# A change to a kernel

A Trainium2 kernel in raw Bass. Each change is traced through the code before it is run; then its result is given, and at the end why.

## The inputs

From the reference program:

~~~python
D_MODEL = 1024
BATCH = 1
SEQ = 1024
DEPTH = 1
D_MIX = D_MODEL
D_POOL = D_MIX // 2
POOL_WINDOWS = (2, 4, 8, 16)
N_POOL_GROUPS = len(POOL_WINDOWS)
POOL_GROUP = D_POOL // N_POOL_GROUPS
HEAD_DIM = 64
D_ATTN = D_MIX - D_POOL
N_HEADS = D_ATTN // HEAD_DIM
N_KV_HEADS = 2
GQA_GROUP = N_HEADS // N_KV_HEADS
D_KV = N_KV_HEADS * HEAD_DIM
WINDOW = 128
BLOCK = 128
IN_WIDTHS = (D_POOL, D_POOL, D_ATTN, D_KV, D_KV, D_ATTN)
D_IN = sum(IN_WIDTHS)
EPS = 1e-6
NEG_INF = -1e30
CHUNK = 64
Q_BLOCK = 128
H_FOX = 8
H_CHK = 8
W_FOX = H_FOX * HEAD_DIM
W_CHK = H_CHK * HEAD_DIM
LEFT_CHUNKS = 8
MAX_REL = 128
N_REL = 2 * MAX_REL + 1
N_BRANCH = 2
D_FF = 4 * D_MODEL
NEG = -1e30
N_IN = 3 * W_FOX + H_FOX + 3 * W_CHK + N_BRANCH * D_MODEL
SPLITS = tuple(np.cumsum([W_FOX, W_FOX, W_FOX, H_FOX, W_CHK, W_CHK, W_CHK]).tolist())
_drawn_inputs = setup_inputs
def setup_inputs(seed=0):
    out = dict(first_inputs(seed))
    for name, value in second_inputs(seed + 1).items():
        if name != "x":
            out[name + "_2"] = value
    return out
def setup_inputs(seed=0):
    import zlib
    import numpy as np
    out = dict(_drawn_inputs(seed))
    spreads = {}
    factors = {'attn_sinks': 5.432,
     'norm1_2': 8.0,
     'rel_bias_2': 3.264,
     'norm2_2': 3.597,
     'final_norm_2': 2.673}
    for name, (base, spread) in spreads.items():
        noise = np.random.default_rng([zlib.crc32(name.encode()), seed]).standard_normal(out[name].shape)
        drawn = base * np.exp(spread * noise) if base else spread * noise
        out[name] = __import__('jax').numpy.asarray(drawn.astype(out[name].dtype))
    for name, factor in factors.items():
        out[name] = (out[name] * factor).astype(out[name].dtype)
    return out
~~~

## The kernel

This version passes the check below. Parts that the changes do not touch are left out, as marked.

~~~python
from contextlib import ExitStack
import concourse.bass as bass
from concourse import mybir
ALU = mybir.AluOpType
ACT = mybir.ActivationFunctionType
F32 = mybir.dt.float32
F32R = mybir.dt.float32r
BF16 = mybir.dt.bfloat16
P = 128
S = 1024
D = 1024
NB = S // P
KT = D // P
HALF = 512
HD = 64
NH = 8
EPS = 1e-6
BIG = 1e30
# ... lines 19 to 27 left out
G_FORGET = 34
G_HEADS2 = 35
# ... lines 30 to 36 stand in the diff
HI_ELSEWHERE = 17
C_POOL, C_PGATE, C_Q, C_K, C_V, C_AGATE = 0, 512, 1024, 1536, 1664, 1792
C_QA, C_KA, C_VA, C_F, C_QC, C_KC, C_VC, C_GA, C_GB = 0, 512, 1024, 1536, 1544, 2056, 2568, 3080, 4104
# ... lines 40 to 43 left out
PAIRS = 4
# ... lines 45 to 58 left out
VALUES_PAIR, MIX_PAIR = (0, 2, 0, 0), (0, 2, 2, 2)
# ... lines 60 to 65 left out
ROOT_BANK = {1: 5, 2: 7}
SINK = 2 * P
# ... lines 68 to 74 left out
    out, first = [], 0
# ... lines 76 to 86 left out
def score_at(nk):
    parts = score_parts(nk)
    return HALF - parts[0] if len(parts) == 2 else 0
# ... lines 90 to 95 stand in the diff
    def done(self, ins):
        ins.then_inc(self.sem, 1)
        self.n += 1
    def wait(self):
        self.eng.wait_ge(self.sem, self.at + self.n)
    def loop(self, times, per, body):
        start = self.at + self.n
        with self.eng.Fori(0, times) as i:
            self.at, self.n = start + i * per, 0
            body(i)
            assert self.n == per, (self.n, per)
        self.at, self.n = start + times * per, 0
def build(nc, x, w_in, pool_w, pool_scale, attn_sinks, w_out, norm_pre, norm_post, norm1_2, w_in_2,
# ... lines 109 to 113 left out
    x1_store = nc.dram_tensor("x1_store", (P, KT, S), F32, kind="Internal").ap()
    base = (nc.sbuf_base + 31) // 32 * 32
    KB = 1024
    used = {"top": base}
    def place(name, shape, dtype, offset):
        return nc.alloc_sbuf_tensor_at(name, shape, dtype, offset=offset)
# ... lines 120 to 127 left out
    w_base = used["top"]
    w_hi = keep("w_hi", [P, 2, 4, P], F32R)
    w_lo = keep("w_lo", [P, 2, 4, P], F32R)
    h_hi = keep("h_hi", [P, KT, S], F32R)
    h_lo = keep("h_lo", [P, KT, S], F32R)
    rstd = keep("rstd", [P, S], F32)
    ident = keep("ident", [P, P], F32)
    ones = keep("ones", [P, P], F32R)
    rms = keep("rms", [P, 4, NB], F32)
    mean_w = keep("mean_w", [P, 1], F32)
    ident_b = keep("ident_b", [P, P], BF16)
    causal_b = keep("causal_b", [P, P], BF16)
    gains = keep("gains", [P, 5, KT], F32)
# ... lines 141 to 154 left out
    X = place("X", [P, KT, S], F32, X0)
    O0 = X0 + 32 * KB
    O = place("O", [P, KT, S], F32, O0)
    T0 = O0 + 32 * KB
    def t_at(name, shape, dtype, kib):
        return place(name, shape, dtype, T0 + int(kib * KB))
    sq = t_at("sq", [P, 2, S], F32, 40)
    sumsq = t_at("sumsq", [P, S], F32, 48)
    diag = [t_at("diag_hi", [P, S], F32R, 40), t_at("diag_lo", [P, S], F32R, 44)]
# ... lines 164 to 197 left out
    RAW_SET, HI_SET, LO_SET = (raw, raw_b), (w_hi, w_hi_b), (w_lo, w_lo_b)
# ... lines 199 to 203 left out
    o_hi = place("o_hi", [P, KT, S], F32R, X0)
    o_lo = place("o_lo", [P, KT, S], F32R, O0)
# ... lines 206 to 215 stand in the diff
        return ap.bitcast(F32)
    with ExitStack() as ctx:
        ps = ctx.enter_context(nc.psum_tensor("ps", [P, 8, HALF], F32))
        def pair(n):
            return ps[:, 2 * n:2 * n + 2, :].rearrange("p b n -> p (b n)")
        def bank(n, cols=HALF):
            return ps[:, n, 0:cols]
        def sem(name):
            return ctx.enter_context(nc.semaphore(name))
# ... lines 225 to 231 left out
        weights_split = sem("weights_split")
        halves_done = sem("halves_done")
        pairs_free = sem("pairs_free")
# ... lines 235 to 238 left out
        operand_ready = sem("operand_ready")
        squared = sem("squared")
        summed = sem("summed")
        mean_done = sem("mean_done")
        root_made = sem("root_made")
        diag_made = sem("diag_made")
        spread_done = sem("spread_done")
        rstd_ready = sem("rstd_ready")
# ... lines 247 to 280 left out
        x1_loaded = [sem(f"x1_loaded{k}") for k in range(KT)]
# ... lines 282 to 286 left out
        rel_stored = sem("rel_stored")
        band_stored = sem("band_stored")
# ... lines 289 to 296 stand in the diff
        y_turned = sem("y_turned")
        y_made = [sem("y_made0"), sem("y_made1")]
        out_stored = [sem(f"out_stored{n}") for n in range(4)]
        block = ctx.enter_context(nc.Block())
        w_in_v = w_in.rearrange("(k p) n -> p k n", p=P)
        w_in2_v = w_in_2.rearrange("(k p) n -> p k n", p=P)
        w_out_v = w_out.rearrange("(k p) n -> p k n", p=P)
        w_out2_v = w_out_2.rearrange("(k p) n -> p k n", p=P)
# ... lines 305 to 311 stand in the diff
                if before is not None:
                    sp.wait_ge(weights_split, before - 1)
                    sp.sem_inc(slots_begun)
                sp.dma_start(raw[:, slot], src).then_inc(raw_loaded[slot], 16)
            def chunk(g, w, col, w_second=None, first=False):
                if not isinstance(col, int):
                    col = sp.snap(col)
                for half in range(2):
                    if w_second is None:
                        src = w[:, 4 * half:4 * half + 4, bass.ds(col, P)]
                    else:
                        src = (w, w_second)[half][:, :, bass.ds(col, P)]
                    load(None if first else 2 * g + half, half, src)
# ... lines 325 to 341 left out
            for c in range(OUT1_CHUNKS + FQK_CHUNKS):
# ... lines 343 to 346 left out
                for half in range(2):
# ... lines 348 to 350 left out
                    sp.dma_start(RAW_SET[c % 2][:, half],
                                 w[:, 4 * half:4 * half + 4, col:col + P]).then_inc(sem_, 16)
            chunk(G_HEADS2 + 2, w_in2_v, C_VC)
            for g0, cols, j0 in ((G_HEADS2, (C_QC, C_KC, C_VC), 1), (G_HEADS2 + 12, (C_QA, C_KA, C_VA), 0)):
                with sp.Fori(j0, PAIRS) as j:
                    for n in range(3):
                        chunk(g0 + 3 * j + n, w_in2_v, cols[n] + j * P)
            with sp.Fori(0, 8) as i:
# ... lines 359 to 371 stand in the diff
            for n in range(4):
                sp.wait_ge(out_stored[n], 16 * (NB // 4))
        @block.gpsimd
        def _(pool):
            made = Count(pool, pool_made)
# ... lines 377 to 400 left out
            def chunk(g, first=False, raw_before=0, hi_before=0, slot_used=None):
                for half in range(2):
                    pool.wait_ge(raw_loaded[half], 16 * (g + 1 - raw_before))
                    if slot_used is not None:
                        pool.wait_ge(halves_done, slot_used + half)
                    elif not first:
                        pool.wait_ge(halves_done, 2 * g + half - 1)
                    pool.tensor_tensor(w_hi[:, half].rearrange("p k n -> p (k n)"),
                                       raw[:, half].rearrange("p k n -> p (k n)"),
                                       f32(ones[:, 0:1]).broadcast_to([P, 4 * P]), ALU.mult).then_inc(hi_made, 1)
                    pool.wait_ge(hi_made, 2 * g + half + 1 - hi_before)
                    pool.tensor_tensor(w_lo[:, half], raw[:, half], f32(w_hi[:, half]),
                                       ALU.subtract).then_inc(weights_split, 1)
            def chunks(g0, g1, **before):
                with pool.Fori(g0, g1) as g:
                    chunk(g, **before)
# ... lines 417 to 423 left out
            for c in range(1, OUT1_CHUNKS + FQK_CHUNKS):
                g, extra = G_OUT1 + c, c - OUT1_CHUNKS
                for half in range(2):
# ... lines 427 to 431 left out
                    else:
# ... lines 433 to 438 left out
                        elif extra < 0:
                            pool.wait_ge(halves_done, 2 * g + half - 3)
                        pool.tensor_tensor(hi.rearrange("p k n -> p (k n)"), src.rearrange("p k n -> p (k n)"),
                                           f32(ones[:, 0:1]).broadcast_to([P, 4 * P]), ALU.mult).then_inc(hi_made, 1)
# ... lines 443 to 449 stand in the diff
                half, kk = k // 4, k % 4
                if order is None:
                    order, slot = 2 * g + half, half
                else:
                    slot = order % 2
                if k == 0:
                    pe.wait_ge(pairs_free, g + 3 - dist_)
# ... lines 457 to 472 left out
            def chunk(g, to, dist_=2, **operand):
                for k in range(KT):
                    k_step(g, k, to, dist_, **operand)
            def mean_square(n):
                tokens = range(NB)
                if n in (1, 2):
                    pe.wait_ge(y_summed, KT * n)
                    tokens = range(4 * (n - 1), 4 * n)
                elif n == 3:
# ... lines 482 to 489 stand in the diff
                for part in range(2):
                    pe.wait_ge(diag_made, 2 * n + part + 1)
                    if n in (1, 2):
# ... lines 493 to 500 stand in the diff
                half, kk = k // 4, k % 4
                c = slice(n * HALF, (n + 1) * HALF)
# ... lines 503 to 699 left out
            with pe.Fori(1, 8) as i:
                g = G_GATES2 + 3 * i
                chunk(g, 0, dist_=2)
                chunk(g + 1, 1, dist_=3)
                chunk(g + 2, 2, dist_=3, hi=o_hi, lo=o_lo, split=3)
# ... lines 705 to 726 stand in the diff
                                      X[:, k, i * P:(i + 1) * P], ident[:])
                if ks[-1] == KT - 1:
# ... lines 729 to 735 stand in the diff
            for i in range(3):
                turn_result(i, [KT - 1])
# ... lines 738 to 745 left out
        def _(act):
# ... lines 747 to 757 left out
                load(fbias[:], forget_bias_2.rearrange("a h -> h a"))
                load(rel_in[:], rel_tail)
# ... lines 760 to 780 stand in the diff
                act.activation(q[a, hh], tmp[a], ACT.Copy, scale=-(HD ** -0.5)).then_inc(staged_hi, 1)
            def round_k(g, k, part, src=tmp):
                act.wait_ge(pairs_free, g + 3)
                hh, moved = part
                a = slice(0, HD) if hh == 0 else slice(HD, P)
                dst = slice(0, HD) if hh == moved else slice(HD, P)
                act.activation(k[dst, hh], src[a], ACT.Copy).then_inc(staged_hi, 1)
# ... lines 788 to 1007 left out
            act.wait_ge(halves_done, 2 * (G_OUT2 - 1))
            for k in range(KT):
# ... lines 1010 to 1035 stand in the diff
            act.wait_ge(scale_ready, 1)
            for i in range(1, NB, 2):
                act.wait_ge(y_turned, i + 1)
                if i >= 4:
                    act.wait_ge(out_stored[i % 4], 16)
                act.activation(y_out[:, i % 4], pair(Y_PAIR[i % 4]), ACT.Copy,
                               scale=rms[:, 2, i:i + 1]).then_inc(y_made[1], 1)
        @block.vector
        def _(dve):
            mine = Count(dve, own)
            def operand_lo(s, k, src, gain, hi=h_hi, lo=h_lo):
                dve.wait_ge(operand_hi, KT * s + k + 1)
                if gain is None:
                    ins = dve.tensor_tensor(lo[:, k], src[:, k], f32(hi[:, k]), ALU.subtract)
                else:
                    ins = dve.scalar_tensor_tensor(out=lo[:, k], in0=src[:, k], scalar=gains[:, gain, k:k + 1],
                                                   in1=f32(hi[:, k]), op0=ALU.mult, op1=ALU.subtract)
# ... lines 1053 to 1065 stand in the diff
                ms, root, y, t = (rms[:, c, 0:cols] for c in range(4))
                if n in ROOT_BANK:
                    ms, z, t = (ps[:, ROOT_BANK[n], 8 * c:8 * c + cols] for c in range(3))
# ... lines 1069 to 1076 left out
                    for part, col in enumerate((z, t)):
                        dve.tensor_tensor(diag[part][:, (n - 1) * HALF:n * HALF].rearrange("p (b n) -> p b n", n=P),
                                          ident[:].rearrange("p (a n) -> p a n", a=1).broadcast_to([P, cols, P]),
# ... lines 1080 to 1086 stand in the diff
                else:
                    mine.done(ins)
# ... lines 1089 to 1092 left out
                if n == 5:
                    dve.tensor_tensor(y, y, t, ALU.mult).then_inc(scale_ready, 1)
                    return
# ... lines 1096 to 1102 stand in the diff
                    if part == 0:
                        step(dve.tensor_tensor(t, y, f32(y_hi[:, 0:cols]), ALU.subtract))
            def step(ins):
                mine.done(ins)
                mine.wait()
# ... lines 1108 to 1458 left out
            gates(KT - 1)
            for k in range(KT - 1):
# ... lines 1461 to 1497 stand in the diff
            for i in range(0, NB, 2):
                dve.wait_ge(y_turned, i + 1)
                if i >= 4:
                    dve.wait_ge(out_stored[i % 4], 16)
                dve.tensor_scalar(y_out[:, i % 4], pair(Y_PAIR[i % 4]), rms[:, 2, i:i + 1], None,
                                  ALU.mult).then_inc(y_made[0], 1)
# ... lines 1504 to 1522 left out
    done = run_bass_kernel_spmd(nc, [arrays], core_ids=[0])
    return done.results[0]["out"]
~~~

## The check

Each version is built for the chip and then run in the instruction-level simulator with its race detector on. The run must end, and the outputs must be finite and agree with the reference within bounds. A version can fail by a data race, a semaphore race, a deadlock, NaN or inf, wrong values, a read of memory that it has not written, or a refusal by the build. The simulator fills memory that was never written with NaN and refuses most reads of bytes that still belong to an earlier tile.

## Change 1, to the kernel above

~~~diff
--- before.py
+++ after.py
@@ -30,7 +30,11 @@
 G_GATES2 = 59
 G_OUT2 = 83
 G_MLP = 91
-G_END = 155
+PAIRS_UP = 16
+W_SLOTS = 4
+ROWS = (0, 4, 1, 5, 2, 6, 3, 7)
+BANK_A, BANK_C, BANK_D = (4, 5), 6, 7
+N1, N2 = slice(0, 512), slice(512, 1024)
 OUT1_CHUNKS = 16
 FQK_CHUNKS = 3
 RAW_ELSEWHERE = 9
@@ -90,6 +94,22 @@
 UNITS = {k: units_of(k)[0] for k in (SWA, FOX, CHK)}
 GROUPS = {k: units_of(k)[1] for k in (SWA, FOX, CHK)}
 GROUP0 = {SWA: 0, CHK: PAIRS * GROUPS[SWA], FOX: PAIRS * (GROUPS[SWA] + GROUPS[CHK])}
+def weight_order():
+    order = [("P1", 0), ("P5", 0), ("P6", 0)]
+    for i in range(PAIRS_UP):
+        last = i + 1 == PAIRS_UP
+        if i:
+            order += [(f"D{j}", i - 1) for j in range(4)]
+        order += [("P2", i), ("P7", i)]
+        if not last:
+            order += [("P1", i + 1)]
+        order += [("P4", i), ("P3", i)]
+        if not last:
+            order += [("P6", i + 1), ("P5", i + 1)]
+    return order + [(f"D{j}", PAIRS_UP - 1) for j in range(4)]
+W_ORDER = weight_order()
+W_AT = {op: n for n, op in enumerate(W_ORDER)}
+P_AT = {op: n for n, op in enumerate(op for op in W_ORDER if op[0][0] == "P")}
 class Count:
     def __init__(self, eng, sem):
         self.eng, self.sem, self.at, self.n = eng, sem, 0, 0
@@ -206,10 +226,36 @@
     g_z = t_at("g_z", [P, 2, S], F32, 4)
     merge = t_at("merge", [P, KT, S], F32, 12)
     g_m = t_at("g_m", [P, 2, S], F32, 44)
-    relu = t_at("relu", [P, 2, S], F32, 32)
-    hid = t_at("hid", [P, 2, S], F32, 40)
-    u_hi = t_at("u_hi", [P, KT, S], F32R, 0)
-    u_lo = place("u_lo", [P, KT, S], F32R, O0)
+    def z_at(name, shape, dtype, kib):
+        return place(name, shape, dtype, O0 + kib * KB)
+    def in_h(name, shape, dtype, kib):
+        return place(name, shape, dtype, H0 + kib * KB)
+    H0 = w_base + 8 * KB
+    HALF_K = [P, 4, HALF]
+    b11, t1, t2, b21, t3 = ((z_at(f"{n}_hi", HALF_K, F32R, 16 * i), z_at(f"{n}_lo", HALF_K, F32R, 16 * i + 8))
+                            for i, n in enumerate(("b11", "t1", "t2", "b21", "t3")))
+    b22, t4 = ((in_h(f"{n}_hi", HALF_K, F32R, 16 * i), in_h(f"{n}_lo", HALF_K, F32R, 16 * i + 8))
+               for i, n in enumerate(("b22", "t4")))
+    OPERAND = {"P1": b11, "P2": b21, "P3": b22, "P4": t4, "P5": t1, "P6": t2, "P7": t3}
+    BLOCK_K = [P, 4, 2 * P]
+    up_1 = [z_at("up_10", BLOCK_K, F32, 80), z_at("up_11", BLOCK_K, F32, 102)]
+    up_2 = [place("up_20", BLOCK_K, F32, base), z_at("up_21", BLOCK_K, F32, 88)]
+    W_SLOT = [P, 4, P]
+    slot_hi = [z_at("slot_hi0", W_SLOT, F32R, 84), place("slot_hi1", W_SLOT, F32R, w_base),
+               place("slot_hi2", W_SLOT, F32R, w_base + 2 * KB), in_h("slot_hi3", W_SLOT, F32R, 48)]
+    slot_lo = [z_at("slot_lo0", W_SLOT, F32R, 86), place("slot_lo1", W_SLOT, F32R, w_base + 4 * KB),
+               place("slot_lo2", W_SLOT, F32R, w_base + 6 * KB), in_h("slot_lo3", W_SLOT, F32R, 50)]
+    t1_f, t2_f, t3_f = (z_at(f"{n}_f", [P, HALF], F32, 88 + 2 * i) for i, n in enumerate(("t1", "t2", "t3")))
+    t4_f = [z_at("t4_f0", [P, HALF], F32, 92), in_h("t4_f1", [P, HALF], F32, 62)]
+    hid_hi_t = in_h("hid_hi_t", [P, 2, S], F32R, 32)
+    hid_lo_t = in_h("hid_lo_t", [P, 2, S], F32R, 40)
+    s1_t = [in_h("s1_0", [P, HALF], F32, 52), in_h("s1_1", [P, HALF], F32, 54)]
+    down_raw = [in_h("down_raw0", [P, 2, 2 * P], F32, 56), in_h("down_raw1", [P, 2, 2 * P], F32, 58)]
+    sum_up = in_h("sum_up", W_SLOT, F32, 60)
+    r_t = z_at("r_t", [P, 2, S], F32, 94)
+    sq_m = z_at("sq_m", [P, 2, S], F32, 94)
+    diag_m = [z_at("diag_m_hi", [P, S], F32R, 94), z_at("diag_m_lo", [P, S], F32R, 98)]
+    sumsq_m = z_at("sumsq_m", [P, S], F32, 102)
     y_out = t_at("y_out", [P, 4, D], F32, 0)
     x_in = place("x_in", [P, NB, D], F32, O0)
     def f32(ap):
@@ -289,8 +335,28 @@
         branch_hi = sem("branch_hi")
         branch_ready = sem("branch_ready")
         merged = sem("merged")
-        hid_hi = sem("hid_hi")
-        hidden_ready = sem("hidden_ready")
+        u_mid = sem("u_mid")
+        u_hi_made = sem("u_hi_made")
+        u_lo_made = sem("u_lo_made")
+        t4_mid = sem("t4_mid")
+        t4_hi_made = sem("t4_hi_made")
+        t4_ready = sem("t4_ready")
+        b22_hi_made = sem("b22_hi_made")
+        b22_ready = sem("b22_ready")
+        up_1_loaded = [sem("up_1_loaded0"), sem("up_1_loaded1")]
+        up_2_loaded = [sem("up_2_loaded0"), sem("up_2_loaded1")]
+        down_loaded = [sem("down_loaded0"), sem("down_loaded1")]
+        slot_hi_made = sem("slot_hi_made")
+        w_made = sem("w_made")
+        p_done = sem("p_done")
+        down_done = sem("down_done")
+        s1_made = sem("s1_made")
+        c_read = sem("c_read")
+        d_read = sem("d_read")
+        r_made = sem("r_made")
+        hid_hi_made = sem("hid_hi_made")
+        hid_ready = sem("hid_ready")
+        x_added = sem("x_added")
         x_gained = sem("x_gained")
         mean_read = sem("mean_read")
         scale_ready = sem("scale_ready")
@@ -305,7 +371,7 @@
         wa_v = w_branch_a_2.rearrange("(k p) n -> p k n", p=P)
         wb_v = w_branch_b_2.rearrange("(k p) n -> p k n", p=P)
         up_v = w_up_2.rearrange("(k p) n -> p k n", p=P)
-        down_v = w_down_2.rearrange("(c k p) n -> c p k n", k=KT, p=P)
+        down_v = w_down_2.rearrange("(k p) n -> p k n", p=P)
         @block.sync
         def _(sp):
             def load(before, slot, src):
@@ -359,13 +425,37 @@
                 chunk(G_GATES2 + 3 * i, w_in2_v, C_GA + i * P)
                 chunk(G_GATES2 + 3 * i + 1, w_in2_v, C_GB + i * P)
                 chunk(G_GATES2 + 3 * i + 2, wa_v, i * P, w_second=wb_v)
-            with sp.Fori(0, 8) as i:
-                chunk(G_OUT2 + i, w_out2_v, i * P)
-            for c in range(4):
-                with sp.Fori(0, 8) as i:
-                    chunk(G_MLP + 16 * c + i, up_v, c * D + i * P)
-                with sp.Fori(0, 8) as i:
-                    chunk(G_MLP + 16 * c + 8 + i, down_v[c], i * P)
+            with sp.Fori(0, 4) as i:
+                chunk(G_OUT2 + 2 * i, w_out2_v, i * P)
+                chunk(G_OUT2 + 2 * i + 1, w_out2_v, (i + 4) * P)
+            def load_up(i):
+                if i >= 2:
+                    sp.wait_ge(w_made, W_AT["P3", i - 2] + 1)
+                elif i == 0:
+                    sp.wait_ge(merged, KT)
+                else:
+                    sp.wait_ge(mean_done, 5)
+                    sp.wait_ge(u_lo_made, 20)
+                cols = slice(2 * P * i, 2 * P * (i + 1))
+                sp.dma_start(up_1[i % 2][:], up_v[:, 0:4, cols]).then_inc(up_1_loaded[i % 2], 16)
+                if i == 0:
+                    sp.wait_ge(weights_split, 2 * G_MLP)
+                sp.dma_start(up_2[i % 2][:], up_v[:, 4:8, cols]).then_inc(up_2_loaded[i % 2], 16)
+            def load_down(i):
+                for j in range(4):
+                    n = 4 * i + j
+                    if n >= 2:
+                        before_last = (f"D{(n - 2) % 4}", (n - 2) // 4)
+                        sp.wait_ge(w_made, W_AT[before_last] + 1)
+                    sp.dma_start(down_raw[n % 2][:], down_v[:, 2 * i:2 * i + 2, 2 * P * j:2 * P * (j + 1)]
+                                 ).then_inc(down_loaded[n % 2], 16)
+            load_up(0)
+            load_up(1)
+            for i in range(1, PAIRS_UP):
+                if i + 1 < PAIRS_UP:
+                    load_up(i + 1)
+                load_down(i - 1)
+            load_down(PAIRS_UP - 1)
             for i in range(NB):
                 sp.wait_ge(y_made[i % 2], i // 2 + 1)
                 sp.dma_start(out[0, i * P:(i + 1) * P, :], y_out[:, i % 4]).then_inc(out_stored[i % 4], 16)
@@ -443,7 +533,70 @@
                         pool.wait_ge(hi_made, 2 * (G_OUT1 + 1) + (half + 1 if c == 1 else c + 1))
                     pool.tensor_tensor(lo, src, f32(hi), ALU.subtract).then_inc(weights_split, 1)
             chunk(G_HEADS2 + 2, raw_before=RAW_ELSEWHERE, hi_before=HI_ELSEWHERE, slot_used=2 * (G_OUT1 + 14) + 1)
-            chunks(G_HEADS2 + 3, G_END, raw_before=RAW_ELSEWHERE, hi_before=HI_ELSEWHERE)
+            chunks(G_HEADS2 + 3, G_MLP, raw_before=RAW_ELSEWHERE, hi_before=HI_ELSEWHERE)
+            def split_to_slot(op, src):
+                n = W_AT[op]
+                slot = n % W_SLOTS
+                if n >= W_SLOTS:
+                    name, i = W_ORDER[n - W_SLOTS]
+                    if name[0] == "P":
+                        pool.wait_ge(p_done, P_AT[name, i] + 1)
+                    else:
+                        pool.wait_ge(down_done, 8 * i + 2 * int(name[1]) + 2)
+                elif slot:
+                    pool.wait_ge(halves_done, 2 * G_MLP - (1 if slot == 1 else 0))
+                if src.shape[1] == 2:
+                    hi = slot_hi[slot][:].rearrange("p (k a) n -> p k (a n)", k=2)
+                    lo = slot_lo[slot][:].rearrange("p (k a) n -> p k (a n)", k=2)
+                    one = f32(ones[:, 0:1]).rearrange("p (a b) -> p a b", a=1).broadcast_to([P, 2, 2 * P])
+                else:
+                    hi, lo = slot_hi[slot][:], slot_lo[slot][:]
+                    one = f32(ones[:, 0:1]).rearrange("p (a b) -> p a b", a=1).broadcast_to([P, 4, P])
+                pool.tensor_tensor(hi, src, one, ALU.mult).then_inc(slot_hi_made, 1)
+                pool.wait_ge(slot_hi_made, n + 1)
+                pool.tensor_tensor(lo, src, f32(hi), ALU.subtract).then_inc(w_made, 1)
+            def block(i, row, col):
+                t = (up_1, up_2)[col - 1][i % 2]
+                return t[:, :, (row - 1) * P:row * P]
+            def combine(dst, a, b, op):
+                made.done(pool.tensor_tensor(dst, a, b, op))
+                made.wait()
+            def sums(i):
+                pool.wait_ge(up_2_loaded[i % 2], 16 * (i // 2 + 1))
+                pool.wait_ge(w_made, W_AT["P1", i] + 1)
+                if i == 0:
+                    pool.wait_ge(halves_done, 2 * G_MLP)
+                combine(sum_up[:], block(i, 2, 1), block(i, 2, 2), ALU.add)
+                combine(block(i, 2, 1), block(i, 2, 1), block(i, 1, 1), ALU.subtract)
+                combine(block(i, 1, 1), sum_up[:], block(i, 1, 1), ALU.subtract)
+            pool.wait_ge(up_1_loaded[0], 16)
+            split_to_slot(("P1", 0), block(0, 1, 1))
+            sums(0)
+            split_to_slot(("P5", 0), sum_up[:])
+            split_to_slot(("P6", 0), block(0, 1, 1))
+            for i in range(PAIRS_UP):
+                for j in range(4 if i else 0):
+                    n = 4 * (i - 1) + j
+                    pool.wait_ge(down_loaded[n % 2], 16 * (n // 2 + 1))
+                    split_to_slot((f"D{j}", i - 1), down_raw[n % 2][:])
+                split_to_slot(("P2", i), block(i, 1, 2))
+                split_to_slot(("P7", i), block(i, 2, 1))
+                if i + 1 < PAIRS_UP:
+                    pool.wait_ge(up_1_loaded[(i + 1) % 2], 16 * ((i + 1) // 2 + 1))
+                    split_to_slot(("P1", i + 1), block(i + 1, 1, 1))
+                split_to_slot(("P4", i), block(i, 2, 2))
+                pool.wait_ge(w_made, W_AT["P2", i] + 1)
+                combine(block(i, 1, 2), block(i, 1, 2), block(i, 1, 1), ALU.subtract)
+                split_to_slot(("P3", i), block(i, 1, 2))
+                if i + 1 < PAIRS_UP:
+                    pool.wait_ge(w_made, W_AT["P5", i] + 1)
+                    sums(i + 1)
+                    split_to_slot(("P6", i + 1), block(i + 1, 1, 1))
+                    split_to_slot(("P5", i + 1), sum_up[:])
+            for j in range(4):
+                n = 4 * (PAIRS_UP - 1) + j
+                pool.wait_ge(down_loaded[n % 2], 16 * (n // 2 + 1))
+                split_to_slot((f"D{j}", PAIRS_UP - 1), down_raw[n % 2][:])
         @block.tensor
         def _(pe):
             def k_step(g, k, to, dist_, hi=h_hi, lo=h_lo, ready=None, split=None, order=None):
@@ -482,8 +635,9 @@
                     pe.wait_ge(x1_summed, 2 * KT)
                 else:
                     pe.wait_ge(summed, KT * (1 + max(n - 3, 0)))
+                sums, to = (sumsq, 6) if n < 4 else (sumsq_m, 0 if n == 4 else 6)
                 for i, b in enumerate(tokens):
-                    mm = pe.matmul(ps[:, 6, i:i + 1], sumsq[:, b * P:(b + 1) * P], mean_w[:],
+                    mm = pe.matmul(ps[:, to, i:i + 1], sums[:, b * P:(b + 1) * P], mean_w[:],
                                    start=True, stop=True)
                 mm.then_inc(mean_done, 1)
             def spread_rms(n):
@@ -493,8 +647,9 @@
                         mm = pe.matmul(bank(8 - n), ones[:], diag[part][:, (n - 1) * HALF:n * HALF],
                                        start=part == 0, stop=part == 1)
                         continue
+                    d, to = (diag, 6) if n < 4 else (diag_m, 2)
                     for b in range(2):
-                        mm = pe.matmul(bank(6 + b), ones[:], diag[part][:, b * HALF:(b + 1) * HALF],
+                        mm = pe.matmul(bank(to + b), ones[:], d[part][:, b * HALF:(b + 1) * HALF],
                                        start=part == 0, stop=part == 1)
                 mm.then_inc(spread_done, 1)
             def half_step(k, n, to, w1, w2):
@@ -705,22 +860,81 @@
             with pe.Fori(0, 4) as i:
                 chunk(G_OUT2 + 2 * i, 0, ready=(operand_ready, 3 * KT + 1))
                 chunk(G_OUT2 + 2 * i + 1, 1)
-            for c in range(4):
-                def up(i, b):
-                    chunk(G_MLP + 16 * c + 2 * i + b, b, hi=u_hi, lo=u_lo, ready=(operand_ready, 4 * KT + 1))
-                first = 0
-                if c == 0:
-                    up(0, 0)
-                    mean_square(4)
-                    up(0, 1)
+            def product(name, i, to, first=True):
+                n = W_AT[name, i]
+                hi, lo = slot_hi[n % W_SLOTS], slot_lo[n % W_SLOTS]
+                b_hi, b_lo = OPERAND[name]
+                pe.wait_ge(w_made, n + 1)
+                for k in range(4):
+                    if i == 0:
+                        if name == "P4":
+                            pe.wait_ge(t4_ready, k + 1)
+                        elif name == "P3":
+                            pe.wait_ge(b22_ready, k + 1)
+                        else:
+                            pe.wait_ge(u_lo_made, 5 * k + {"P1": 1, "P5": 2, "P2": 3, "P6": 4, "P7": 5}[name])
+                    o = bank(to)
+                    pe.matmul(o, hi[:, k], b_hi[:, k], start=first and k == 0, stop=False, skip_group_check=not first)
+                    pe.matmul(o, hi[:, k], b_lo[:, k], start=False, stop=False, skip_group_check=not first)
+                    mm = pe.matmul(o, lo[:, k], b_hi[:, k], start=False, stop=first and k == 3,
+                                   skip_group_check=not first)
+                mm.then_inc(p_done, 1)
+            def first_of_a(i):
+                if i >= 2:
+                    pe.wait_ge(r_made, 4 * (i - 2) + (1 if i > 2 else 4))
+                product("P1", i, BANK_A[i % 2])
+            def first_of_d(i):
+                if i:
+                    pe.wait_ge(d_read, 3 * i)
+                product("P6", i, BANK_D)
+            def first_of_c(i):
+                if i:
+                    pe.wait_ge(c_read, 2 * i)
+                product("P5", i, BANK_C)
+            def down(i):
+                pe.wait_ge(hid_ready, 4 * i + 4)
+                for q in range(8):
+                    n, m = W_AT[f"D{q // 2}", i], 8 * i + q
+                    hi = slot_hi[n % W_SLOTS][:].rearrange("p (k a) n -> p k a n", k=2)
+                    lo = slot_lo[n % W_SLOTS][:].rearrange("p (k a) n -> p k a n", k=2)
+                    if q % 2 == 0:
+                        pe.wait_ge(w_made, n + 1)
+                    if m >= 2:
+                        pe.wait_ge(x_added, m - 1)
+                    else:
+                        pe.wait_ge(rstd_ready, 3)
+                    for k in range(2):
+                        w1, w2 = hi[:, k, q % 2], lo[:, k, q % 2]
+                        for b in range(2):
+                            c = slice(b * HALF, (b + 1) * HALF)
+                            o = bank(2 * (q % 2) + b)
+                            pe.matmul(o, w1, hid_hi_t[:, k, c], start=k == 0, stop=False)
+                            pe.matmul(o, w1, hid_lo_t[:, k, c], start=False, stop=False)
+                            mm = pe.matmul(o, w2, hid_hi_t[:, k, c], start=False, stop=k == 1)
+                    mm.then_inc(down_done, 1)
+            first_of_a(0)
+            first_of_c(0)
+            mean_square(4)
+            first_of_d(0)
+            for i in range(PAIRS_UP):
+                if i:
+                    down(i - 1)
+                pe.wait_ge(s1_made, i + 1)
+                product("P2", i, BANK_A[i % 2], first=False)
+                pe.wait_ge(d_read, 3 * i + 1)
+                product("P7", i, BANK_D, first=False)
+                if i == 0:
                     spread_rms(4)
-                    first = 1
-                with pe.Fori(first, 4) as i:
-                    up(i, 0)
-                    up(i, 1)
-                with pe.Fori(0, 4) as i:
-                    chunk(G_MLP + 16 * c + 8 + 2 * i, 0, ready=(hidden_ready, KT * c + 1))
-                    chunk(G_MLP + 16 * c + 9 + 2 * i, 1)
+                if i + 1 < PAIRS_UP:
+                    first_of_a(i + 1)
+                pe.wait_ge(d_read, 3 * i + 2)
+                product("P4", i, BANK_D, first=False)
+                pe.wait_ge(c_read, 2 * i + 1)
+                product("P3", i, BANK_C, first=False)
+                if i + 1 < PAIRS_UP:
+                    first_of_d(i + 1)
+                    first_of_c(i + 1)
+            down(PAIRS_UP - 1)
             def turn_result(i, ks):
                 for k in ks:
                     mm = pe.transpose(ps[:, 2 * Y_PAIR[i % 4] + k // 4, (k % 4) * P:(k % 4 + 1) * P],
@@ -729,7 +943,7 @@
                     mm.then_inc(y_turned, 1)
             pe.wait_ge(x_gained, KT - 1)
             turn_result(0, range(KT - 1))
-            pe.wait_ge(pairs_free, G_END + 2)
+            pe.wait_ge(x_added, 8 * PAIRS_UP)
             for i in (1, 2):
                 turn_result(i, range(KT - 1))
             pe.wait_ge(x_gained, KT)
@@ -760,21 +974,24 @@
             def operand_hi_k(k, src, gain, hi=h_hi):
                 scale = 1.0 if gain is None else gains[:, gain, k:k + 1]
                 act.activation(hi[:, k], src[:, k], ACT.Copy, scale=scale).then_inc(operand_hi, 1)
-            def square(n, k, src):
+            def square(n, k, src, row=None):
+                row = k if row is None else row
                 if KT * n + k >= 2:
                     act.wait_ge(summed, KT * n + k - 1)
-                act.activation(sq[:, k % 2], src[:, k], ACT.Square).then_inc(squared, 1)
-            def inverse_rms(n, readers):
+                act.activation((sq_m if n else sq)[:, k % 2], src[:, row], ACT.Square).then_inc(squared, 1)
+            def inverse_rms(n, readers, between=None):
                 act.wait_ge(mean_done, n + 1)
                 cols = 4 if n in (1, 2) else NB
-                act.activation(rms[:, 1, 0:cols], bank(6, cols), ACT.Sqrt,
+                act.activation(rms[:, 1, 0:cols], bank(0 if n == 4 else 6, cols), ACT.Sqrt,
                                bias=eps_col[:, 0:1]).then_inc(root_made, 1)
                 if n in (1, 2, 5):
                     return
+                if between is not None:
+                    between()
                 act.wait_ge(spread_done, n + 1)
                 if readers is not None:
                     act.wait_ge(*readers)
-                act.activation(rstd[:], pair(3), ACT.Copy).then_inc(rstd_ready, 1)
+                act.activation(rstd[:], pair(1 if n == 4 else 3), ACT.Copy).then_inc(rstd_ready, 1)
             def round_q(g, q, hh):
                 act.wait_ge(pairs_free, g + 3)
                 a = slice(0, HD) if hh == 0 else slice(HD, P)
@@ -1010,26 +1227,63 @@
                 act.wait_ge(merged, k + 1)
                 operand_hi_k(k, merge, None)
             act.wait_ge(halves_done, 2 * G_OUT2)
+            for k in ROWS:
+                act.dma_start(X[:, k], x1_store[:, k]).then_inc(x1_loaded[k], 16)
+            for j, row in enumerate(ROWS):
+                kk, scale = row % 4, gains[:, 3, row:row + 1]
+                act.wait_ge(pairs_free, G_OUT2 + j + 3)
+                if row < 4:
+                    act.activation(b11[0][:, kk], X[:, row, N1], ACT.Copy, scale=scale).then_inc(u_hi_made, 1)
+                    act.wait_ge(u_mid, 3 * kk + 1)
+                    mine.done(act.activation(t1_f[:], t1_f[:], ACT.Copy, scale=scale))
+                    mine.wait()
+                    act.activation(t1[0][:, kk], t1_f[:], ACT.Copy).then_inc(u_hi_made, 1)
+                else:
+                    act.activation(b21[0][:, kk], X[:, row, N1], ACT.Copy, scale=scale).then_inc(u_hi_made, 1)
+                    act.wait_ge(u_mid, 3 * kk + 2)
+                    act.activation(t2[0][:, kk], t2_f[:], ACT.Copy).then_inc(u_hi_made, 1)
+                    act.wait_ge(u_mid, 3 * kk + 3)
+                    act.activation(t3[0][:, kk], t3_f[:], ACT.Copy).then_inc(u_hi_made, 1)
+                square(1, j, X, row=row)
+            def keep_first(i):
+                act.wait_ge(p_done, P_AT["P1", i] + 1)
+                if i >= 2:
+                    act.wait_ge(d_read, 3 * (i - 1))
+                elif i == 0:
+                    act.wait_ge(halves_done, 2 * G_MLP)
+                act.activation(s1_t[i % 2][:], bank(BANK_A[i % 2]), ACT.Copy).then_inc(s1_made, 1)
+            def hidden(i, n, f, c):
+                act.wait_ge(r_made, n + 1)
+                r = r_t[:, f, c]
+                mine.done(act.activation(r, r, ACT.Square))
+                mine.wait()
+                if i:
+                    act.wait_ge(down_done, 8 * i)
+                act.activation(hid_hi_t[:, f, c], r, ACT.Copy).then_inc(hid_hi_made, 1)
+            def late_operands():
+                keep_first(0)
+                for k in range(4):
+                    act.wait_ge(t4_mid, k + 1)
+                    act.activation(t4[0][:, k], t4_f[k % 2][:], ACT.Copy).then_inc(t4_hi_made, 1)
+                    act.activation(b22[0][:, k], X[:, k + 4, N2], ACT.Copy,
+                                   scale=gains[:, 3, k + 4:k + 5]).then_inc(b22_hi_made, 1)
+            inverse_rms(4, (pairs_free, G_OUT2 + 2), between=late_operands)
+            for i in range(PAIRS_UP):
+                if i == 0:
+                    keep_first(1)
+                    hidden(0, 0, 1, N2)
+                    hidden(0, 1, 1, N1)
+                    hidden(0, 2, 0, N2)
+                    hidden(0, 3, 0, N1)
+                    continue
+                hidden(i, 4 * i, 0, N1)
+                hidden(i, 4 * i + 1, 1, N2)
+                if i + 1 < PAIRS_UP:
+                    keep_first(i + 1)
+                hidden(i, 4 * i + 2, 1, N1)
+                hidden(i, 4 * i + 3, 0, N2)
             for k in range(KT):
-                act.dma_start(X[:, k], x1_store[:, k]).then_inc(x1_loaded[k], 16)
-            for k in range(KT):
-                act.wait_ge(pairs_free, G_OUT2 + k + 3)
-                operand_hi_k(k, X, 3, u_hi)
-                square(1, k, X)
-            inverse_rms(4, (pairs_free, G_OUT2 + 2))
-            for c in range(4):
-                def up(i):
-                    for b in range(2):
-                        g = G_MLP + 16 * c + 2 * i + b
-                        act.wait_ge(pairs_free, g + 3)
-                        mine.done(act.activation(hid[:, b], relu[:, b], ACT.Square))
-                        mine.wait()
-                        act.wait_ge(halves_done, 2 * (G_MLP + 16 * c))
-                        act.activation(h_hi[:, bass.ds(2 * i + b, 1)].rearrange("p a n -> p (a n)"),
-                                       hid[:, b], ACT.Copy).then_inc(hid_hi, 1)
-                mine.loop(4, 2, up)
-            for k in range(KT):
-                act.wait_ge(pairs_free, G_END - KT + k + 3)
+                act.wait_ge(x_added, 8 * (PAIRS_UP - 1) + k + 1)
                 square(2, k, X)
                 act.activation(X[:, k], X[:, k], ACT.Copy, scale=gains[:, 4, k:k + 1]).then_inc(x_gained, 1)
             inverse_rms(5, None)
@@ -1053,13 +1307,14 @@
                 ins.then_inc(operand_ready, 1)
             def add_square(n, k):
                 dve.wait_ge(squared, KT * n + k + 1)
+                sums, squares = (sumsq_m, sq_m) if n else (sumsq, sq)
                 if k == 0:
                     if n:
                         dve.wait_ge(mean_done, n + 3)
-                    dve.tensor_copy(sumsq[:], sq[:, 0]).then_inc(summed, 1)
+                    dve.tensor_copy(sums[:], squares[:, 0]).then_inc(summed, 1)
                 else:
                     dve.wait_ge(summed, KT * n + k)
-                    dve.tensor_tensor(sumsq[:], sumsq[:], sq[:, k % 2], ALU.add).then_inc(summed, 1)
+                    dve.tensor_tensor(sums[:], sums[:], squares[:, k % 2], ALU.add).then_inc(summed, 1)
             def inverse_root(n):
                 dve.wait_ge(root_made, n + 1)
                 cols = 4 if n in (1, 2) else NB
@@ -1080,7 +1335,7 @@
                                           col.rearrange("p (b a) -> p b a", a=1).broadcast_to([P, cols, P]),
                                           ALU.mult).then_inc(diag_made, 1)
                     return
-                ins = dve.tensor_scalar(ms, bank(6, cols), EPS, None, ALU.add)
+                ins = dve.tensor_scalar(ms, bank(0 if n == 4 else 6, cols), EPS, None, ALU.add)
                 if n == 5:
                     ins.then_inc(mean_read, 1)
                     dve.wait_ge(mean_read, 1)
@@ -1096,7 +1351,7 @@
                 step(dve.tensor_tensor(y, y, t, ALU.mult))
                 step(dve.tensor_scalar(y_hi[:, 0:cols], y, 1.0, None, ALU.mult))
                 for part, col in enumerate((f32(y_hi[:, 0:cols]), t)):
-                    dve.tensor_tensor(diag[part][:].rearrange("p (b n) -> p b n", n=P),
+                    dve.tensor_tensor((diag_m if n == 4 else diag)[part][:].rearrange("p (b n) -> p b n", n=P),
                                       ident[:].rearrange("p (a n) -> p a n", a=1).broadcast_to([P, cols, P]),
                                       col.rearrange("p (b a) -> p b a", a=1).broadcast_to([P, cols, P]),
                                       ALU.mult).then_inc(diag_made, 1)
@@ -1461,37 +1716,138 @@
                 operand_lo(5, k, merge, None)
             merge_branches(KT - 1)
             operand_lo(5, KT - 1, merge, None)
-            def add_to_residual(g, to, n):
-                dve.wait_ge(halves_done, 2 * g + 2)
-                row = X[:, bass.ds(n, 1)].rearrange("p a n -> p (a n)")
-                dve.tensor_tensor(row, pair(to), row, ALU.add).then_inc(pairs_free, 1)
+            for j, row in enumerate(ROWS):
+                kk, scale = row % 4, gains[:, 3, row:row + 1]
+                dve.wait_ge(x1_loaded[row], 16)
+                dve.wait_ge(halves_done, 2 * (G_OUT2 + j) + 2)
+                dve.tensor_tensor(X[:, row], pair(j % 2), X[:, row], ALU.add).then_inc(pairs_free, 1)
+                dve.wait_ge(pairs_free, G_OUT2 + j + 3)
+                if row < 4:
+                    if kk:
+                        dve.wait_ge(u_lo_made, 5 * kk)
+                        dve.wait_ge(u_mid, 3 * kk)
+                    dve.tensor_tensor(t1_f[:], X[:, row, N2], X[:, row, N1], ALU.subtract).then_inc(u_mid, 1)
+                    dve.wait_ge(u_hi_made, 5 * kk + 1)
+                    dve.scalar_tensor_tensor(out=b11[1][:, kk], in0=X[:, row, N1], scalar=scale, in1=f32(b11[0][:, kk]),
+                                             op0=ALU.mult, op1=ALU.subtract).then_inc(u_lo_made, 1)
+                    dve.wait_ge(u_hi_made, 5 * kk + 2)
+                    dve.tensor_tensor(t1[1][:, kk], t1_f[:], f32(t1[0][:, kk]), ALU.subtract).then_inc(u_lo_made, 1)
+                else:
+                    dve.scalar_tensor_tensor(out=t2_f[:], in0=X[:, row, N2], scalar=scale, in1=t1_f[:],
+                                             op0=ALU.mult, op1=ALU.subtract).then_inc(u_mid, 1)
+                    dve.wait_ge(u_mid, 3 * kk + 2)
+                    dve.scalar_tensor_tensor(out=t3_f[:], in0=X[:, kk, N1], scalar=gains[:, 3, kk:kk + 1], in1=t2_f[:],
+                                             op0=ALU.mult, op1=ALU.subtract).then_inc(u_mid, 1)
+                    dve.wait_ge(u_hi_made, 5 * kk + 3)
+                    dve.scalar_tensor_tensor(out=b21[1][:, kk], in0=X[:, row, N1], scalar=scale, in1=f32(b21[0][:, kk]),
+                                             op0=ALU.mult, op1=ALU.subtract).then_inc(u_lo_made, 1)
+                    dve.wait_ge(u_hi_made, 5 * kk + 4)
+                    dve.tensor_tensor(t2[1][:, kk], t2_f[:], f32(t2[0][:, kk]), ALU.subtract).then_inc(u_lo_made, 1)
+                    dve.wait_ge(u_hi_made, 5 * kk + 5)
+                    dve.wait_ge(u_mid, 3 * kk + 3)
+                    dve.tensor_tensor(t3[1][:, kk], t3_f[:], f32(t3[0][:, kk]), ALU.subtract).then_inc(u_lo_made, 1)
+                add_square(1, j)
+            inverse_root(4)
+            def keep_v(i):
+                dve.wait_ge(p_done, P_AT["P6", i] + 1)
+                dve.wait_ge(s1_made, i + 1)
+                if i:
+                    dve.wait_ge(hid_ready, 4 * i)
+                dve.tensor_tensor(r_t[:, 0, N2], bank(BANK_D), s1_t[i % 2][:], ALU.add).then_inc(d_read, 1)
+            def keep_u3(i):
+                dve.wait_ge(p_done, P_AT["P7", i] + 1)
+                dve.tensor_tensor(r_t[:, 1, N2], bank(BANK_D), s1_t[i % 2][:], ALU.add).then_inc(d_read, 1)
+            def add_22(i):
+                dve.wait_ge(d_read, 3 * i + 2)
+                dve.tensor_tensor(r_t[:, 1, N2], bank(BANK_C), r_t[:, 1, N2], ALU.add).then_inc(c_read, 1)
+            def add_21(i):
+                dve.wait_ge(p_done, P_AT["P4", i] + 1)
+                dve.tensor_tensor(r_t[:, 1, N1], bank(BANK_D), s1_t[i % 2][:], ALU.add).then_inc(d_read, 1)
+            def add_12(i):
+                dve.wait_ge(p_done, P_AT["P3", i] + 1)
+                dve.tensor_tensor(r_t[:, 0, N2], bank(BANK_C), r_t[:, 0, N2], ALU.add).then_inc(c_read, 1)
+            def relu_sum(f, c, read, n):
+                dve.wait_ge(read, n)
+                dve.scalar_tensor_tensor(out=r_t[:, f, c], in0=r_t[:, f, c], scalar=0.0, in1=rstd[:, c],
+                                         op0=ALU.max, op1=ALU.mult).then_inc(r_made, 1)
+            def relu_11(i):
+                dve.wait_ge(p_done, P_AT["P2", i] + 1)
+                dve.scalar_tensor_tensor(out=r_t[:, 0, N1], in0=bank(BANK_A[i % 2]), scalar=0.0, in1=rstd[:, N1],
+                                         op0=ALU.max, op1=ALU.mult).then_inc(r_made, 1)
+            def rest(n, f, c):
+                dve.wait_ge(hid_hi_made, n + 1)
+                dve.tensor_tensor(hid_lo_t[:, f, c], r_t[:, f, c], f32(hid_hi_t[:, f, c]),
+                                  ALU.subtract).then_inc(hid_ready, 1)
+            def t4_sum(k):
+                if k >= 2:
+                    dve.wait_ge(t4_ready, k - 1)
+                step(dve.scalar_tensor_tensor(out=t4_f[k % 2][:], in0=X[:, k + 4, N1], scalar=gains[:, 3, k + 4:k + 5],
+                                              in1=f32(t2[0][:, k]), op0=ALU.mult, op1=ALU.subtract))
+                dve.tensor_tensor(t4_f[k % 2][:], t4_f[k % 2][:], f32(t2[1][:, k]), ALU.subtract).then_inc(t4_mid, 1)
+            def t4_rest(k):
+                dve.wait_ge(t4_hi_made, k + 1)
+                dve.tensor_tensor(t4[1][:, k], t4_f[k % 2][:], f32(t4[0][:, k]), ALU.subtract).then_inc(t4_ready, 1)
+            def b22_rest(k):
+                dve.wait_ge(b22_hi_made, k + 1)
+                dve.scalar_tensor_tensor(out=b22[1][:, k], in0=X[:, k + 4, N2], scalar=gains[:, 3, k + 4:k + 5],
+                                         in1=f32(b22[0][:, k]), op0=ALU.mult, op1=ALU.subtract).then_inc(b22_ready, 1)
+            def add_down(i, q):
+                m = 8 * i + q
+                dve.wait_ge(down_done, m + 1)
+                if m >= 8:
+                    dve.wait_ge(x_added, m - 7)
+                dve.tensor_tensor(X[:, q], pair(q % 2), X[:, q], ALU.add).then_inc(x_added, 1)
+            dve.wait_ge(u_lo_made, 20)
+            dve.wait_ge(halves_done, 2 * G_MLP)
+            t4_sum(0)
+            t4_sum(1)
+            dve.wait_ge(spread_done, 4)
+            keep_v(0)
+            t4_rest(0)
+            t4_sum(2)
+            t4_rest(1)
+            t4_sum(3)
+            keep_u3(0)
+            t4_rest(2)
+            t4_rest(3)
+            for k in range(4):
+                b22_rest(k)
+            add_22(0)
+            add_21(0)
+            add_12(0)
+            dve.wait_ge(rstd_ready, 3)
+            relu_sum(1, N2, c_read, 1)
+            relu_sum(1, N1, d_read, 3)
+            relu_sum(0, N2, c_read, 2)
+            relu_11(0)
+            rest(0, 1, N2)
+            rest(1, 1, N1)
+            rest(2, 0, N2)
+            rest(3, 0, N1)
+            keep_v(1)
+            dve.wait_ge(b22_ready, 4)
+            dve.wait_ge(t4_ready, 4)
+            dve.wait_ge(pairs_free, G_MLP + 2)
+            for i in range(1, PAIRS_UP):
+                for q in range(8):
+                    add_down(i - 1, q)
+                dve.wait_ge(hid_ready, 4 * i)
+                relu_11(i)
+                keep_u3(i)
+                add_22(i)
+                relu_sum(1, N2, c_read, 2 * i + 1)
+                rest(4 * i, 0, N1)
+                add_21(i)
+                relu_sum(1, N1, d_read, 3 * i + 3)
+                rest(4 * i + 1, 1, N2)
+                add_12(i)
+                relu_sum(0, N2, c_read, 2 * i + 2)
+                rest(4 * i + 2, 1, N1)
+                rest(4 * i + 3, 0, N2)
+                if i + 1 < PAIRS_UP:
+                    keep_v(i + 1)
             for k in range(KT):
-                dve.wait_ge(x1_loaded[k], 16)
-                add_to_residual(G_OUT2 + k, k % 2, k)
-                operand_lo(6, k, X, 3, u_hi, u_lo)
-                add_square(1, k)
-            inverse_root(4)
-            for c in range(4):
-                with dve.Fori(0, 4) as i:
-                    for b in range(2):
-                        g = G_MLP + 16 * c + 2 * i + b
-                        dve.wait_ge(halves_done, 2 * g + 2)
-                        dve.wait_ge(rstd_ready, 3)
-                        dve.scalar_tensor_tensor(out=relu[:, b], in0=pair(b), scalar=0.0, in1=rstd[:],
-                                                 op0=ALU.max, op1=ALU.mult).then_inc(pairs_free, 1)
-                        dve.wait_ge(hid_hi, KT * c + 2 * i + b + 1)
-                        row = bass.ds(2 * i + b, 1)
-                        dve.tensor_tensor(h_lo[:, row].rearrange("p a n -> p (a n)"), hid[:, b],
-                                          f32(h_hi[:, row].rearrange("p a n -> p (a n)")),
-                                          ALU.subtract).then_inc(hidden_ready, 1)
-                if c < 3:
-                    with dve.Fori(0, 4) as i:
-                        for b in range(2):
-                            g = G_MLP + 16 * c + 8 + 2 * i + b
-                            dve.wait_ge(pairs_free, g + 2)
-                            add_to_residual(g, b, 2 * i + b)
-            for k in range(KT):
-                add_to_residual(G_END - KT + k, k % 2, k)
+                add_down(PAIRS_UP - 1, k)
                 add_square(2, k)
             inverse_root(5)
             dve.wait_ge(scale_ready, 1)
~~~

### Trace

1. Hunks in order.
   - Constants: four weight slots, banks A (4, 5), C 6, D 7, and `weight_order` with `W_AT` and `P_AT`.
   - Placements: operands at `O0`, in the old `h_hi`/`h_lo` region (`in_h`), and over raw and `w_hi`/`w_lo`.
   - Semaphores: `u_mid` to `x_added` replace `hid_hi` and `hidden_ready`.
   - SP: OUT2 columns reordered; `load_up` and `load_down`.
   - Pool: `split_to_slot`, `sums`, `combine`.
   - PE: `product`, `down`; mean and spread for n == 4 go to bank 0 and banks 2, 3, from `sumsq_m` and `diag_m`.
   - ACT: rows in `ROWS` order, `keep_first`, `late_operands`, `hidden`.
   - DVE: operand rests, keeps, sums, relu, `add_down`.

2. Algebra. `sums` leaves S1 = A21+A22 in `sum_up`, A21−A11 in block 21 and S2 = S1−A11 in block 11; later block 12 becomes A12−S2. T1 = B12−B11 and T2 = B22−T1. `t3_f` = B11−T2 = B12−B22, so the two sign changes in P7 cancel. `t4_f` = B21−T2, the negated T4, so `add_21` adds. Bank A holds P1+P2 = C11, D builds P6+P7+P4, and C builds P5+P3. `r_t` receives C12, C21 and C22 correctly.

3. Issue orders. `W_ORDER` begins P1 0, P5 1, P6 2, P2 3, P7 4, P1' 5, P4 6, P3 7, P6' 8, P5' 9, D0–D3 10–13. Pool splits in that order. PE consumes P2, P7, P1', P4, P3, P6', P5', then `down(0)`, the same order. Does a slot get reused too early? n = 5 uses slot 1 and waits `p_done` for P5(0); n = 14 reuses D0's slot after `down_done` 2. For the last trip, i = 15, no P1', P6' or P5' appears in either list. The counts agree.

4. Could SP block? `load_up(1)` waits `mean_done` 5, and `mean_square(4)` precedes the PE loop. `load_up(2)` waits for P3(0), which Pool reaches needing only pair 1. `load_down(0)` follows, and Pool needs it only in trip 1. In a middle trip, i = 8, `load_up(9)` waits for P3(7), which Pool reaches after D(6), already issued by trip 7. The last `load_down(15)` follows `load_down(14)`. No cycle appears here.

5. Old tenants. Slot 1 lies over the first halves of `w_hi`/`w_lo` and waits `halves_done` 2*G_MLP−1; slots 2 and 3 wait for 2*G_MLP. `sum_up`, `s1_t`, `t4` and `b22` all follow `halves_done` 2*G_MLP. `up_20` waits `weights_split` 2*G_MLP; its tenant's lines are left out. `up_21` (88–92 KiB) covers `t1_f` and `t2_f` and waits `u_lo_made` 20; `up_11` covers `sumsq_m` and waits `mean_done` 5. The `in_h` placements end at exactly 64 KiB, the two 32 KiB halves. Earlier tenants above the printed T placements are left out.

6. `u_lo_made` per kk counts b11 1, t1 2, b21 3, t2 4, t3 5. The PE offsets {P1 1, P5 2, P2 3, P6 4, P7 5} match. OUT2 chunk j = 1 loads column 4, which is `ROWS[1]`, and DVE adds `pair(1)`.

7. PSUM. Does a read of bank D overlap P7 or P4? P7 waits `d_read` 1 and P4 waits `d_read` 2. P3 waits `c_read` 1. P2 waits `s1_made`, and P1(2) waits `r_made` 4. `product(first=False)` has no start flag, so, as the Trainium skill states for PSUM, it accumulates where the written bits remain set; no other start touches those banks in between. For bank 0, DVE's `ms` read follows `root_made`, which orders it after ACT's Sqrt.

8. The shared region at 94–102 KiB needs the same care. `r_t`, `sq_m` and `diag_m` all live there. `diag_m` hi is 94–98 and lo is 98–102. `r_t[:, 0, N2]` is 96–98, the second half of hi. `r_t[:, 1, N2]` is 100–102, the second half of lo. Who reads `diag_m`, and what holds the `r_t` writers back? The reader is `spread_rms(4)`: `ones[:], d[part][:, b * HALF:(b + 1) * HALF]`. DVE's guard before `keep_v(0)` is `dve.wait_ge(spread_done, 4)`.

9. Is 4 the right count? `spread_rms(n)` increments once, and ACT waits `spread_done, n + 1`. For n = 3 that is 4 and for n = 4 it is 5. `rstd_ready` 3 is likewise the third copy, after n = 0 and n = 3. So 4 is met by the earlier norm, and the guard does not cover the spread for n = 4.

10. Does anything else order it? PE runs `product("P2", 0…)`, `pe.wait_ge(d_read, 3 * i + 1)` = 1, `product("P7", 0…)`, then `spread_rms(4)`. `d_read` 1 comes from `keep_v(0)`. So `keep_v(0)` always finishes before the spread and has already put P6+P1 values over columns 512–1023 of `diag_m` hi. That order is fixed by semaphores, so it is an overwrite, not a race: the N2 half of `rstd` is then summed from the wrong numbers.

11. `keep_u3(0)` next. It waits `p_done` for P7(0), then writes `r_t[:, 1, N2]`, 100–102. P7's last matmul raises that count, and the four spread matmuls follow it on PE. Part 1, b = 1 reads exactly 100–102. Does a DVE wait in between imply the spread? `t4_rest(0)`, `t4_sum(2)`, `t4_rest(1)` and `t4_sum(3)` wait on `t4_hi_made`, `t4_ready` and `own`. ACT raises `t4_hi_made` inside `between()`, before its `spread_done` wait. `rstd_ready` 3 is awaited on DVE only after `add_12(0)`. No chain runs from the spread's read to this write, nor from this write to the read: `d_read` 2 is awaited by PE only before P4, after the spread. The pair is unordered.

12. `add_22(0)` rewrites the same bytes and follows only `d_read` 2, so it is equally unordered with the spread. `add_21(0)` follows P4, and PE completes matmuls in program order, so it comes after the spread.

13. Remaining places. `square(2)` over `r_t` follows `x_added`, after the last `rest`. `relu_11(i)` waits for the previous `hid_ready`, and `hidden` waits `down_done` 8i before rewriting `hid_hi_t`. `rest(4i)` follows `hid_hi_made` and hence that same wait. The final `turn_result` waits `x_added` 128, which is 8 × 16. These close.

14. Ranking. Two faults come from the stale count and the position of the spread. The `rstd` corruption is certain but shows only in final values. The unordered DVE write against the PE read of `diag_m` lo exists on every run's ordering graph and is met during trip 0, so a race detector should report it first. Forecast: a data race, with wrong values next if the detector were blind to it.

Verdict before the run: it fails with a data race (chance of passing: 4 in 100).

### Result

The version read memory that it had not written, or went out of bounds.

~~~text
RuntimeError: Attempt to read data for sbuf tensor diag_m_hi_171 (id: 128) accessed memory that's potentially conflicting with
  - r_t_169 (line 139, 
~~~

## Trying a fix

Steps 8 to 10 found it: `r_t_169` (line 139, then cut) owns 96–98 KiB of `diag_m_hi_171` (id 128) when the spread reads it. The repair needs count 5 and `spread_rms(4)` before PE's `d_read` 1 wait; count 5 alone would deadlock.

~~~diff
--- before.py
+++ after.py
@@ -922,8 +922,8 @@
                 pe.wait_ge(s1_made, i + 1)
                 product("P2", i, BANK_A[i % 2], first=False)
+                if i == 0:
+                    spread_rms(4)
                 pe.wait_ge(d_read, 3 * i + 1)
                 product("P7", i, BANK_D, first=False)
-                if i == 0:
-                    spread_rms(4)
                 if i + 1 < PAIRS_UP:
                     first_of_a(i + 1)
@@ -1802,5 +1802,5 @@
             t4_sum(0)
             t4_sum(1)
-            dve.wait_ge(spread_done, 4)
+            dve.wait_ge(spread_done, 5)
             keep_v(0)
             t4_rest(0)
~~~

Every `r_t` writer now follows the last `diag_m` read. The new wait closes no cycle: the spread needs `diag_made` 10, which DVE raises earlier, and P2 needs only Pool and `keep_first(0)`. ACT copies banks 2 and 3 into `rstd` before `down(0)` writes them. The remaining risk is a second fault in the long new section or beneath a left-out placement, hidden until now by the early stop. Chance of passing: 82 in 100.

The patched version passed the check.

The run confirms that the two edits together pass the check; the patched version was not run on a chip. They cure the fault, since the spread now finishes before `keep_v(0)`. The forecast's "P2 needs only Pool and `keep_first(0)`" is false: P2 at i = 0 also waits for `u_lo_made` up to 18, which DVE raises before that wait.

## Why change 1 failed

The deciding rule is the check's: most reads of bytes that still belong to another tensor are refused, and the spread matmul's read of `diag_m` is one of them. The semaphores fix which tensor holds them.

Before the change, `hid` shared `diag`'s bytes at 40, but ACT wrote `hid` only after `inverse_rms(4, ...)` had waited for the spread.

A chip would be harmed: the code's own order puts wrong numbers into half of `rstd` (not run).

The trace in hindsight. Step 14 went wrong. Step 10 had already established that `keep_v(0)` "always finishes before the spread", so the certain fault was in hand. Step 14 set it aside as showing "only in final values" and put the unordered `keep_u3(0)` write against `diag_m` lo first. That assumed an overwritten tensor can still be read in the simulator. The message shows that the simulator refuses such a read, and `for part in range(2)` makes the hi read come before the lo read that step 11 worried about.

Step 14 was right to name both the stale count and the position of the spread; the patched version changes both.

The possible race of steps 11 and 12 is gone from the patched version, since `keep_u3(0)` and `add_22(0)` follow `dve.wait_ge(spread_done, 5)` on DVE.

To carry over. When a change places two tensors on the same bytes, follow the semaphores from the new tensor's first write to the old tensor's last read; if the write is forced to come first, forecast the refused read ahead of any race that the run can meet only later.
